# A change to a kernel

A Trainium2 kernel in raw Bass. Each change is traced through the code before it is run; then its result is given, and at the end why.

## The inputs

From the reference program:

~~~python
D_MODEL = 1024
BATCH = 1
SEQ = 1024
DEPTH = 1
N_META = 16
EPS = 1e-6
ATT_HEADS = 8
Q_LORA = 384
KV_LORA = 256
QK_NOPE = 128
QK_ROPE = 64
V_HEAD = 128
ROPE_THETA = 10000.0
ATT_WIDTH = ATT_HEADS * V_HEAD
Q_BLOCK = 128
SSM_HEADS = 16
SSM_HEAD_DIM = 64
SSM_WIDTH = SSM_HEADS * SSM_HEAD_DIM
SSM_GROUPS = 2
SSM_HEADS_PER_GROUP = SSM_HEADS // SSM_GROUPS
SSM_STATE = 128
CONV_K = 4
CHUNK = 128
CONV_DIM = SSM_WIDTH + 2 * SSM_GROUPS * SSM_STATE
MIX_WIDTH = ATT_WIDTH + SSM_WIDTH
D_FF = 4 * D_MODEL
IN_SPLITS = (Q_LORA, KV_LORA, QK_ROPE, SSM_WIDTH, CONV_DIM, SSM_HEADS)
IN_WIDTH = sum(IN_SPLITS)
IN_OFFSETS = tuple(int(v) for v in np.cumsum(IN_SPLITS)[:-1])
kernel_name = "hymba_mla_ssd_sandwich_layer"
_drawn_inputs = setup_inputs
def setup_inputs(seed: int = 0) -> dict:
    key = jax.random.key(seed)
    ks = jax.random.split(key, 24)
    f32 = jnp.float32
    def nrm(k, shape, fan_in):
        return jax.random.normal(k, shape, f32) * (fan_in ** -0.5)
    def gain(k, shape):
        return 1.0 + 0.05 * jax.random.normal(k, shape, f32)
    dt0 = jnp.exp(jax.random.uniform(ks[10], (DEPTH, SSM_HEADS), f32) * (jnp.log(0.1) - jnp.log(0.001)) + jnp.log(0.001))
    return {
        "x": jax.random.normal(ks[0], (BATCH, SEQ, D_MODEL), f32),
        "meta_tokens": jax.random.normal(ks[1], (N_META, D_MODEL), f32),
        "norm_mix_pre": gain(ks[2], (DEPTH, D_MODEL)),
        "w_in": nrm(ks[3], (DEPTH, D_MODEL, IN_WIDTH), D_MODEL),
        "q_a_norm": gain(ks[4], (DEPTH, Q_LORA)),
        "w_q_up": nrm(ks[5], (DEPTH, Q_LORA, ATT_HEADS * (QK_NOPE + QK_ROPE)), Q_LORA),
        "kv_a_norm": gain(ks[6], (DEPTH, KV_LORA)),
        "w_kv_up": nrm(ks[7], (DEPTH, KV_LORA, ATT_HEADS * (QK_NOPE + V_HEAD)), KV_LORA),
        "conv_w": nrm(ks[8], (DEPTH, CONV_K, CONV_DIM), CONV_K),
        "conv_b": 0.01 * jax.random.normal(ks[9], (DEPTH, CONV_DIM), f32),
        "dt_bias": dt0 + jnp.log(-jnp.expm1(-dt0)),
        "a_log": jnp.log(jax.random.uniform(ks[11], (DEPTH, SSM_HEADS), f32, 1.0, 16.0)),
        "d_skip": gain(ks[12], (DEPTH, SSM_HEADS)),
        "ssm_norm": gain(ks[13], (DEPTH, SSM_WIDTH)),
        "w_out": nrm(ks[14], (DEPTH, MIX_WIDTH, D_MODEL), MIX_WIDTH),
        "norm_mix_post": gain(ks[15], (DEPTH, D_MODEL)),
        "norm_mlp_pre": gain(ks[16], (DEPTH, D_MODEL)),
        "w_mlp_up": nrm(ks[17], (DEPTH, D_MODEL, D_FF), D_MODEL),
        "w_mlp_down": nrm(ks[18], (DEPTH, D_FF, D_MODEL), D_FF),
        "norm_mlp_post": gain(ks[19], (DEPTH, D_MODEL)),
    }
def setup_inputs(seed=0):
    import zlib
    import numpy as np
    out = dict(_drawn_inputs(seed))
    spreads = {}
    factors = {'q_a_norm': 8.0, 'kv_a_norm': 8.0, 'conv_b': 39.329, 'd_skip': 8.0, 'ssm_norm': 8.0}
    for name, (base, spread) in spreads.items():
        noise = np.random.default_rng([zlib.crc32(name.encode()), seed]).standard_normal(out[name].shape)
        drawn = base * np.exp(spread * noise) if base else spread * noise
        out[name] = __import__('jax').numpy.asarray(drawn.astype(out[name].dtype))
    for name, factor in factors.items():
        out[name] = (out[name] * factor).astype(out[name].dtype)
    return out
~~~

## The kernel

This version passes the check below. Parts that the changes do not touch are left out, as marked.

~~~python
import numpy as np
import concourse.bass as bass
from concourse import mybir
F32 = mybir.dt.float32
F32R = mybir.dt.float32r
BF16 = mybir.dt.bfloat16
ALU = mybir.AluOpType
ACT = mybir.ActivationFunctionType
AX = mybir.AxisListType
P = 128
D = 1024
SEQ = 1024
# ... lines 13 to 15 left out
NT = SEQ // P
QL, KVL, ROPE, NOPE, VH = 384, 256, 64, 128, 128
HEADS = 8
SSMW, GROUPS, STATE, SH, SHD = 1024, 2, 128, 16, 64
CONVW = SSMW + 2 * GROUPS * STATE
DFF = 4096
# ... lines 22 to 26 left out
RING = 16
# ... lines 28 to 31 left out
        self.nc, self.of = nc, {}
# ... lines 33 to 38 left out
        self.of = {n: s for n, s in self.of.items() if n in keep}
# ... lines 40 to 52 left out
PARAM = {}
_at = 0
for _n, _w in (("pre", KD), ("mlp", KD), ("qa", QL // P), ("kva", KVL // P), ("convw", 4 * CONVW // P), ("convb", CONVW // P)):
    PARAM[_n] = _at
    _at += _w
NPARAM = _at
O_RING = 6144
# ... lines 60 to 63 left out
O_DCOL = O_DT - 64
# ... lines 65 to 67 left out
F_KEPT = ("A11", "A12", "A22", "S1", "S2", "S3", "S4")
# ... lines 69 to 73 left out
    k.nc, k.io, k.sem, m = nc, io, Sems(nc), Map(nc)
# ... lines 75 to 77 left out
    k.par, o = m.at("par", [P, NPARAM], F32, o)
# ... lines 79 to 123 left out
def cut_block(pool, k, fam, n, width, turn=0, by_stages=0, at=None):
    pool.wait_ge(k.sem(f"{fam}_landed{n % STAGES}"), 16 * (n // STAGES + 1) + by_stages)
    src = k.stage[:, n % STAGES, 0:width]
    slot = n % RING if at is None else at
    hi, lo = k.whi[:, slot, 0:width], k.wlo[:, slot, 0:width]
# ... lines 129 to 131 left out
def cut_hi(act, k, fam, n, at=None):
    act.wait_ge(k.sem(f"{fam}_landed{n % STAGES}"), 16 * (n // STAGES + 1))
    slot = n % RING if at is None else at
    act.activation(k.whi[:, slot, :], k.stage[:, n % STAGES, :], ACT.Copy).then_inc(k.sem(fam + "_hi"), 1)
def cut_lo(dve, k, fam, n, at=None):
    slot = n % RING if at is None else at
# ... lines 138 to 149 left out
    for n, (src, dst, name) in enumerate(((k.wq_f, k.wq, "a_q_in"), (k.wk_f, k.wk, "a_k_in"))):
# ... lines 151 to 153 left out
        a, hi, lo = (x[:, :, :].rearrange("p a b -> p (a b)") for x in (src, *dst))
# ... lines 155 to 159 left out
    a, hi, lo = (x[:, :, :, :].rearrange("p a u b -> p (a u b)") for x in (k.wv_f, *k.wv))
# ... lines 161 to 164 left out
def phase_norm(k):
    nc, sem, m, ps, io = k.nc, k.sem, k.map, k.ps, k.io
# ... lines 167 to 176 left out
    junk, _ = m.at("x_junk", [P, D], F32, o)
# ... lines 178 to 183 left out
    own_cols, _ = m.at("cols", [P, 2 * KD], F32, O_DCOL)
    k.dcol, k.wcol = own_cols[:, 0:KD], own_cols[:, KD:2 * KD]
    k.rrow, _ = m.at("r_row", [P, POS], F32, O_RROW)
# ... lines 187 to 283 left out
        for n, (bank, c0, w) in enumerate(RR):
# ... lines 285 to 288 left out
    def on_vector(dve):
        def stats():
            own = sem("rs1")
# ... lines 292 to 393 left out
        for bank, c0, w in RR:
# ... lines 395 to 408 left out
def rsqrt_after(dve, k, r, v, s, t, name, count, own, base=0):
# ... lines 410 to 445 left out
HEAD_USE = """
# ... lines 447 to 453 left out
def phase_project(k):
    nc, sem, m, ps, io, hT = k.nc, k.sem, k.map, k.ps, k.io, k.hT
# ... lines 456 to 465 left out
    xdT, _ = m.at("xdT", [P, 2, SEQ], F32, o - 8 * SEQ)
# ... lines 467 to 554 left out
            eng.wait_ge(sem("z_done"), NT * (c - 4))
# ... lines 556 to 597 left out
                sp.wait_ge(sem("xt2_out"), q + 1)
# ... lines 599 to 662 left out
                    pe.wait_ge(sem("xt2_out"), f)
# ... lines 664 to 747 left out
                mm.then_inc(sem("z_done"), 1)
                if g == 11:
                    dt_sums()
        pe.wait_ge(sem("xt2_out"), NXT)
        pe.wait_ge(sem("p_diff"), 2)
        pe.wait_ge(sem("z_done"), 2 * NT)
# ... lines 754 to 807 left out
    def on_scalar(act):
        def out_x(f, part):
            act.wait_ge(sem("x_turned"), 3 * f + part + 1)
            src = ps[:, 6, :].rearrange("p (a b) -> p a b", b=P) if part == 0 else ps[0:META, 6, 0:P]
            if f < KD:
                if part == 0 and f >= 2:
                    act.wait_ge(sem(f"xt_sent{f % 2}"), 32 * (f // 2))
                dst = xt[:, f % 2, 0:4, :] if part == 0 else xt[0:META, f % 2, NT, :]
                act.activation(dst, src, ACT.Copy).then_inc(sem(f"xt{part}_out"), 1)
            else:
                if f > KD:
                    act.wait_ge(sem("btm_sent" if part == 2 else "bt_sent"), 32 * (f - KD))
                dst = bt[0][:, 0:4, :] if part == 0 else bt[0][0:META, NT, :]
# ... lines 821 to 995 left out
            dve.tensor_scalar(cks[0:rows, t, :], ps[0:rows, t % 4, 0:KVL + ROPE], r_in[0:rows, t:t + 1], None, ALU.mult).then_inc(sem("ck_raw"), 1)
            dve.tensor_scalar(k.dt[0:rows, t, :], ps[0:rows, t % 4, KVL + ROPE:KVL + ROPE + SH], r_in[0:rows, t:t + 1], None, ALU.mult).then_inc(sem("ck_out"), 1)
        def scaled_z(g):
            dve.wait_ge(sem("z_done"), g + 1)
# ... lines 1000 to 1201 left out
    hi, lo = (x[:, q % 2, :, :].rearrange("p a b -> p (a b)") for x in k.wl)
    dve.tensor_tensor(lo, k.ps[:, bank, :], hi.bitcast(F32), ALU.subtract).then_inc(k.sem("s_wlo"), 1)
def phase_attend(k):
    nc, sem, m, ps, io = k.nc, k.sem, k.map, k.ps, k.io
# ... lines 1206 to 1227 left out
    both_at, _ = m.at("s_aT", [P, 2, 2, KD, P], F32R, o_prob - 2 * KD * P * 4)
# ... lines 1229 to 1252 left out
    def turn_bank(b, i, more=True):
# ... lines 1254 to 1259 left out
        c0, w = TC[c]
# ... lines 1261 to 1336 left out
        sp.wait_ge(sem("fresh"), 1)
# ... lines 1338 to 1376 left out
    def on_gpsimd(pool):
# ... lines 1378 to 1382 left out
        def weighted(p):
# ... lines 1384 to 1388 left out
            by = lambda x: x[:, t, 4 * j:4 * j + 4].unsqueeze(2).broadcast_to([P, 4, SHD])
# ... lines 1390 to 1416 left out
                pool.sem_clear(sem(FIRST_USE[-1])).then_inc(sem("fresh"), 1)
# ... lines 1418 to 1438 left out
        for e in range(2):
            if e:
                pool.wait_ge(sem("s_sel"), e)
            pool.tensor_tensor(k.sel[:, :, e, 64 * e:64 * e + 64], k.pick[:, :].bitcast(F32).unsqueeze(2).broadcast_to([P, 4, 64]),
                               k.zero[:, 0:4].unsqueeze(2).broadcast_to([P, 4, 64]), ALU.add).then_inc(sem("s_sel"), 1)
        pool.wait_ge(sem("p_xwhi"), 1)
        for g in range(GROUPS):
            own = slice(512 * g, 512 * g + 512)
            pool.tensor_tensor(k.xh0[1][0:META, own], xwm[:, own], k.xh0[0][0:META, own].bitcast(F32), ALU.subtract).then_inc(sem("p_xwlo"), 1)
        pool.wait_ge(sem("s_run_lo"), 1)
        for q in range(SH // 4):
            if q:
                pool.wait_ge(sem("s_run"), q)
            pool.tensor_tensor(k.run[0][:, 4 * q:4 * q + 4, :], k.turned[:, 0, :].bitcast(F32).unsqueeze(1).broadcast_to([P, 4, P]),
                               k.heads[:, 4 * q:4 * q + 4].unsqueeze(2).broadcast_to([P, 4, P]), ALU.mult).then_inc(sem("s_run"), 1)
# ... lines 1454 to 1459 left out
    def on_tensor(pe):
# ... lines 1461 to 1525 left out
        def turn(h, b, more=True):
# ... lines 1527 to 1617 left out
        pe.wait_ge(sem("fresh"), 1)
# ... lines 1619 to 1632 left out
    def on_scalar(act):
        def high(h, b, more=True):
            for i, (_, p0, np_) in of_block(b):
                act.wait_ge(sem("a_t"), NB * h + i + 1)
                act.activation(pT[0][:, p0:p0 + np_, P * (b % 4):P * (b % 4) + P],
                               ps[:, turn_bank(b, i, more), 0:P * np_].rearrange("p (a b) -> p a b", b=P), ACT.Copy).then_inc(sem("a_t_hi"), 1)
# ... lines 1639 to 1647 left out
        def piece(h, u, n, bank=None):
            act.wait_ge(sem("a_proj"), PIECES * h + n + 1)
            for src, dst in evacs(n, u, piece_bank(n) if bank is None else bank):
                act.activation(dst[0], src, ACT.Copy).then_inc(sem("a_e_hi"), 1)
        def values(i, n):
            act.wait_ge(sem("a_vproj"), VPIECES * i + n + 1)
            src, dst = evac_v(n)
            act.activation(dst[0], src, ACT.Copy).then_inc(sem("a_v_hi"), 1)
# ... lines 1656 to 1708 left out
        act.wait_ge(sem("fresh"), 1)
# ... lines 1710 to 1719 left out
    def on_vector(dve):
# ... lines 1721 to 1735 left out
        def low(h, b, more=True):
# ... lines 1737 to 1744 left out
        def piece(h, u, n, bank=None):
            e = evacs(n, u, piece_bank(n) if bank is None else bank)
            dve.wait_ge(sem("a_e_hi"), NE * h + n + 1)
            for src, dst in e:
                dve.tensor_tensor(dst[1], src, dst[0].bitcast(F32), ALU.subtract).then_inc(sem("a_e_lo"), 1)
        def values(i, n):
            dve.wait_ge(sem("a_v_hi"), VPIECES * i + n + 1)
            src, dst = evac_v(n)
            dve.tensor_tensor(dst[1], src, dst[0].bitcast(F32), ALU.subtract).then_inc(sem("a_v_lo"), 1)
# ... lines 1754 to 1824 left out
        dve.wait_ge(sem("fresh"), 1)
# ... lines 1826 to 1839 left out
GRP = 512
SUB = 256
FIRST_SUB, SUBS = GRP // SUB, DFF // SUB
FT = GRP // P
HALF = RING // 2
LAST = NT - 1
UP = 2 * FT
STEPS = 14
SLOTS = 8
def phase_rest(k):
    nc, sem, m, ps, io = k.nc, k.sem, k.map, k.ps, k.io
# ... lines 1851 to 1855 left out
    o_f1 = o
    o_acc = o_f1 + 8 * SEQ * 4
    slot = lambda n: O_RING + 4096 * n
    def plain(name, shape, o):
        return m.at(name, shape, F32, o)[0]
# ... lines 1861 to 1863 left out
    QA, QB, QC, QD = (plain("t_" + n, Q4, slot(4 + 2 * i)) for i, n in enumerate("abcd"))
    T1 = [x[:, 0:4, 512:1024] for x in HM]
    T2 = split("t2", Q4, slot(0), slot(2))
# ... lines 1867 to 1883 stand in the diff
    W_RAW = [plain(f"dw{i}_raw", [P, 512], x + 2048) for i, x in enumerate(O_W)]
# ... lines 1885 to 1894 stand in the diff
    def w_source(n):
        return room4[:, n % STAGES, :] if n >= FAR else k.stage[:, n % STAGES, :]
# ... lines 1897 to 1904 left out
    assert o <= o_f1
    o_gT = o_f1
# ... lines 1907 to 1909 left out
    assert o == o_acc
    eb, o = m.at("eb", [P, SSMW], F32, o + 320)
    mixs, o = m.at("mixs", [P, D], F32, o)
# ... lines 1913 to 1917 left out
    mix, o = m.at("m_mix", [P, 2, D], F32, o_xw)
    assert o <= o_acc
    wrow, _ = m.at("m_wrow", [P, D], F32, k.o_relu)
    junk, o = m.at("m_junk", [P, D], F32, o_gT)
# ... lines 1922 to 1929 left out
    h, o = m.at("m_h", [P, 2, D], F32, o_acc + 320)
    hn, o = m.at("m_hn", [P, 2, D], F32, o)
# ... lines 1932 to 1943 left out
    nth_mix = {x: i for i, x in enumerate(MIXES)}
    mix_half = {(t, c): 1 - c if (t, c) in ((LAST, 0), (LAST - 1, 1)) else c for t, c in MIXES}
    nth_half = {x: sum(mix_half[y] == mix_half[x] for y in MIXES[:i]) for i, x in enumerate(MIXES)}
    UNITS = [(0, 0), (1, 0), (0, 1), (1, 1)] + [(t, c) for t in range(2, NT - 2) for c in range(2)] + [(NT - 2, 0), (NT - 1, 0), (NT - 2, 1), (NT - 1, 1)]
    unit = {u: i for i, u in enumerate(UNITS)}
    FIRST_MM = {(0, 0): (0, 1), (1, 0): (6, 7), (0, 1): (5, 2), (1, 1): (4, 3)}
    def unit_banks(i):
        return FIRST_MM[UNITS[i]] if i < 4 else ((6, 7), (0, 1))[i % 2]
    FUSED = (0, 1, NT - 2, NT - 1)
# ... lines 1953 to 1955 left out
    stat = {x: i for i, x in enumerate(STATS)}
    up = io["w_mlp_up"][0].rearrange("(k p) (g n) -> g k p n", p=P, n=GRP)
    down = io["w_mlp_down"][0].rearrange("(g j p) (c n) -> g j c p n", p=P, j=FT, n=512)
    up_q = io["w_mlp_up"][0].rearrange("(i k p) (g e n) -> g e i p k n", i=2, p=P, e=2, n=P)
# ... lines 1960 to 1967 left out
    PRODUCTS = ("A11", "S1", "S2", "S4", "S3", "A12", "A22")
    MOVING = {"A11": B11, "S1": T1, "S2": T2, "S4": B22, "S3": T3, "A12": B21, "A22": T4}
# ... lines 1970 to 1978 stand in the diff
        return ps[:, 4 * (i % 2) + which, :]
    DOWN = (("A11", "B11"), ("A12", "B21"), ("S2", "T2"), ("S1", "T1"), ("S3", "T3"), ("S4", "B22"), ("A22", "T4"))
# ... lines 1981 to 1983 left out
    def nth_sum(q):
        return PAIRS * SUMMED.index(q // PAIRS) + q % PAIRS + 1
# ... lines 1986 to 1991 left out
    def on_sync(sp):
# ... lines 1993 to 2030 left out
        def store_h(t):
            sp.wait_ge(sem("m_h"), t + 1)
            sp.dma_start(rows(io["out"][0], t), h[:, t % 2, :]).then_inc(sem(f"m_sent{t % 2}"), 16)
# ... lines 2034 to 2102 left out
        def next_tile(t):
            if t < NT:
                sp.wait_ge(sem("m_mm"), used_before(t))
# ... lines 2106 to 2110 left out
        for t in range(NT):
            if t < 2:
                sp.wait_ge(sem("m_weighted"), t + 1)
# ... lines 2114 to 2118 left out
            if t + 2 < NT:
                if t >= 2:
                    load_mix(t + 2)
                sp.wait_ge(sem("m_hn"), t + 1)
                sp.wait_ge(sem(f"m_sent{t % 2}"), 16 * (t // 2 + 1))
                load_h(t + 2)
            if t == 0:
                up_blocks(0, STAGES)
# ... lines 2127 to 2136 stand in the diff
            for n in range(n0, n1):
                j, h = FIRST[n]
                if (j % 2, h) != (0, 1):
                    sp.wait_ge(sem("v_sq"), n + 1)
                    store_tile(j // 2, {(0, 0): "A11", (1, 0): "A12", (1, 1): "A22"}[j % 2, h], first_tile(n))
        def store_sums(g, done):
            for u, q in enumerate(("S1", "S2", "S3", "S4")):
                sp.wait_ge(sem("f_sum"), done + u + 1)
                store_tile(g, q, (fa if g != 1 else fb)[:, F_TILES.index(q), :])
        def down_f(q):
            p, g = q // PAIRS, q % PAIRS
            sp.dma_start(F_RAW[q % SLOTS][:, :], k.d_f[F_KEPT.index(DOWN[p][0]), g]).then_inc(sem(f"f_in{q % SLOTS}"), 16)
# ... lines 2149 to 2153 left out
            sp.dma_start(W_RAW[q % SLOTS][:, :], down_q[g, j, c]).then_inc(sem(f"w_in{q % SLOTS}"), 16)
        sp.wait_ge(sem("v_cut"), HALF - EARLY)
# ... lines 2156 to 2181 stand in the diff
                sp.wait_ge(sem("v_up"), UP + 7 * i + 3)
                for q in range(4, 6):
                    down_f(q)
                    down_w(q)
                sp.wait_ge(sem("v_up"), UP + 7 * i + 5)
# ... lines 2187 to 2207 stand in the diff
            store_tile(g, "S4", ftile("S4"))
        for q in range(SLOTS, ALL):
            sp.wait_ge(sem("d_used"), q - SLOTS + 1)
            if q == PAIRS - 2:
                sp.wait_ge(sem("f_sent"), 16 * len(F_KEPT) * (PAIRS - 1))
            down_f(q)
            down_w(q)
            if q == 3 * PAIRS:
                sp.dma_start(e_wrow[:, :], io["norm_mlp_post"][0].partition_broadcast(P)).then_inc(sem("e_w_in"), 16)
                sp.dma_start(e_h[:, :], rows(io["out"][0], LAST)).then_inc(sem("m_h_in0"), 16)
# ... lines 2218 to 2221 left out
        for c in (1, 0):
            sp.wait_ge(sem("e_half"), 2 - c)
            sp.dma_start(half(rows(io["out"][0], LAST), c), c_low[:, 3, c, :]).then_inc(sem("m_sent0"), 16)
        sp.wait_ge(sem("e_sent"), 16 * LAST)
        sp.wait_ge(sem("m_sent0"), 16 * NT // 2 + 32)
    def on_gpsimd(pool):
# ... lines 2228 to 2235 left out
        def chunk(t):
# ... lines 2237 to 2246 left out
            if t == 1:
                for q in range(SH // 4):
                    pool.tensor_tensor(run[1][:, 4 * q:4 * q + 4, :], k.turned[:, 1, :].bitcast(F32).unsqueeze(1).broadcast_to([P, 4, P]),
                                       k.heads[:, 4 * q:4 * q + 4].unsqueeze(2).broadcast_to([P, 4, P]), ALU.mult).then_inc(sem("s_run1"), 1)
# ... lines 2251 to 2257 left out
        def early_cut(n):
            pool.wait_ge(sem(f"v_landed{n % STAGES}"), 16)
            src, hi, lo = k.stage[:, n, :], early[:, n, 0, :], early[:, n, 1, :]
            pool.tensor_tensor(src, src, col(k, "mlp", n).broadcast_to([P, 512]), ALU.mult).then_inc(sem("e_step"), 1)
            pool.wait_ge(sem("e_step"), 2 * n + 1)
            pool.tensor_tensor(hi, src, k.zero[:, 0:1].broadcast_to([P, 512]), ALU.add).then_inc(sem("e_step"), 1)
            pool.wait_ge(sem("e_step"), 2 * n + 2)
            pool.tensor_tensor(lo, src, hi.bitcast(F32), ALU.subtract).then_inc(sem("e_cut"), 1)
# ... lines 2266 to 2295 stand in the diff
            pool.wait_ge(sem("v_sq"), count)
            pool.tensor_tensor(at("S1"), at("A21"), at("A22"), ALU.add).then_inc(own, 1)
            pool.wait_ge(own, base + 1)
            pool.tensor_tensor(at("S2"), at("S1"), at("A11"), ALU.subtract).then_inc(own, 1)
# ... lines 2300 to 2316 stand in the diff
            for g in range(PAIRS // 2 * u, PAIRS // 2 * u + PAIRS // 2):
                pool.tensor_tensor(t1buf[:, g, :], b12buf[:, g, :], t1buf[:, g, :], ALU.subtract).then_inc(sem("d_t1"), 1)
# ... lines 2319 to 2334 left out
        for u in range(2):
            pool.wait_ge(sem(f"m_sent{u}"), 16 * NT // 2)
        for t in range(LAST):
            pool.wait_ge(sem("e_scaled"), t + 1)
            pool.dma_start(rows(io["out"][0], t), whole_row(c_top if t < 4 else c_low, t % 4), accum_op=ALU.add).then_inc(sem("e_sent"), 16)
    def on_tensor(pe):
# ... lines 2341 to 2456 left out
        def mm_unit(i):
# ... lines 2458 to 2483 left out
            mm.then_inc(sem("m_mm"), 1)
        def turn(t):
            pe.wait_ge(sem("m_hn"), t + 1)
            if t < 2:
                pe.wait_ge(sem("m_add"), 4)
            else:
                pe.wait_ge(sem("m_lo"), 2 * t - 2)
            for c in range(2):
# ... lines 2492 to 2494 left out
                mm.then_inc(sem("m_turned"), 1)
        def up_bank(n):
            j, h = FIRST[n]
            at = slice(512 * h, 512 * h + 512)
            if n < FT:
                pe.wait_ge(sem("m_add"), len(UNITS) - 1 + n // 2)
            for kk in range(KD):
# ... lines 2502 to 2509 left out
                if n == UP - 1 and kk == 3:
                    mm.then_inc(sem("m_mm"), 1)
            mm.then_inc(sem("v_up"), 1)
        def product(i, n):
# ... lines 2514 to 2517 left out
            if q == "A11":
                pe.wait_ge(sem("v_sq"), (6, 8)[i] if i < 2 else UP + 4 * (i - 1))
            if i == 0 and q in ("S1", "S2", "S3", "A22"):
                pe.wait_ge(sem("x_tlo"), 2 * ("S1", "S2", "S3", "A22").index(q) + 2)
# ... lines 2522 to 2525 left out
            fresh, last = q in ("A11", "S1", "A12"), q in ("S4", "A12", "A22")
# ... lines 2527 to 2530 left out
            mm.then_inc(sem("v_up"), 1)
# ... lines 2532 to 2541 left out
        def down_products():
            pe.wait_ge(sem("fresh"), 2)
            for p in range(len(DOWN)):
                if p == 0:
                    pe.wait_ge(sem("v_sq"), UP + 4 * (STEPS - 1))
                elif p == 1:
                    pe.wait_ge(sem("v_sq"), UP + 4 * STEPS)
# ... lines 2549 to 2579 left out
        pe.wait_ge(sem("m_lo"), 2 * FT)
# ... lines 2581 to 2585 left out
        for n in range(3, UP):
            if n == FT:
                pe.wait_ge(sem("m_lo"), 2 * NT)
# ... lines 2589 to 2593 left out
    def on_scalar(act):
# ... lines 2595 to 2696 left out
        def scaled(t):
            i = stat[2, t]
            act.wait_ge(sem("m_rs"), 5 * i + 5)
            if t >= 2:
                act.wait_ge(sem("m_turned"), 2 * t - 2)
            act.activation(hn[:, t % 2, :], h[:, t % 2, :], ACT.Copy, scale=r[:, i:i + 1]).then_inc(sem("m_hn"), 1)
        def high_tile(t):
            if t == 0:
                act.wait_ge(sem("s_sent"), 32 * NT)
            for c in range(2):
                act.wait_ge(sem("m_turned"), 2 * t + c + 1)
                act.activation(HM[0][:, 4 * c:4 * c + 4, P * t:P * t + P], ps[:, TURN_BANKS[t % 2][c], :].rearrange("p (a b) -> p a b", b=P),
                               ACT.Copy).then_inc(sem("m_hi"), 1)
        def up_cuts(n0, n1):
            for n in range(n0, n1):
                act.wait_ge(sem(f"v_landed{n % STAGES}"), 16 * (n // STAGES + 1))
                act.activation(k.whi[:, n - EARLY, :], k.stage[:, n % STAGES, :], ACT.Copy, scale=col(k, "mlp", n)).then_inc(sem("v_hi"), 1)
        def first_relu(n):
            act.wait_ge(sem("v_up"), n + 1)
            act.activation(first_tile(n), ps[:, FIRST_BANK[n], :], ACT.Relu).then_inc(sem("v_relu"), 1)
# ... lines 2717 to 2722 left out
        scaled(0)
        square(2, 1)
        root(2, 1)
        scaled(1)
        for t in range(2, NT - 2):
# ... lines 2728 to 2732 left out
            scaled(t)
        high_tile(NT - 4)
        act.wait_ge(sem("m_mm"), unit[NT - 1, 0] + 1)
# ... lines 2736 to 2741 left out
        scaled(NT - 2)
# ... lines 2743 to 2746 left out
        scaled(NT - 1)
        def table_high(n, c):
            x, src = TABLES[n]
            if n == 2:
                act.wait_ge(sem("x_tlo"), 2 + c + 1)
# ... lines 2752 to 2761 stand in the diff
        def relu(i, n):
            q, bank, with_kept = RESULTS[n]
            if n == 0:
                act.wait_ge(sem("f_sent"), 16 * len(F_KEPT) * (FIRST_SUB + i - 1))
            if with_kept is None:
                act.wait_ge(sem("v_up"), UP + 7 * i + 7)
            else:
                act.wait_ge(sem("x_sum"), 3 * i + n + 1)
            act.activation(ftile(q), sub_bank(i, bank), ACT.Relu).then_inc(sem("v_relu"), 1)
# ... lines 2771 to 2780 stand in the diff
        for c in range(2):
            table_high(0, c)
        first_relu(7)
        for n in range(1, 4):
            for c in range(2):
                table_high(n, c)
            if n == 1:
# ... lines 2788 to 2802 stand in the diff
            act.wait_ge(sem(f"f_in{s}"), 16 * (q // SLOTS + 1))
            act.activation(F_AT[s][0][:, :], F_RAW[s][:, :], ACT.Copy).then_inc(sem("d_fhi"), 1)
# ... lines 2805 to 2813 left out
        def keep(p, bank, dst):
            act.wait_ge(sem("d_used"), PAIRS * (p + 1))
            for t in range(4):
                act.activation(dst(t), ps[:, bank + t, :], ACT.Copy).then_inc(sem("d_keep"), 1)
        act.wait_ge(sem("fresh"), 2)
        count_e = [0]
        def row_square(src, width, t, column):
# ... lines 2821 to 2823 left out
            act.activation(e_junk[:, 0:width], src, ACT.Square, accum_out=ss[:, column:column + 1]).then_inc(sem("e_sq"), 1)
        for q in range(ALL):
            if q == PAIRS + SLOTS + 1:
                act.wait_ge(sem("f_sent"), 16 * len(F_KEPT) * (PAIRS - 1))
# ... lines 2828 to 2830 left out
            if q == 4 * PAIRS + SLOTS + 1:
                keep(3, LOW, lambda t: c_low[:, t, 1, :])
            if 5 * PAIRS + SLOTS + 2 <= q < 5 * PAIRS + SLOTS + 6:
# ... lines 2834 to 2836 left out
                row_square(c_low[:, t, 1, :], 512, t, 8 + t)
            if 6 * PAIRS + SLOTS + 2 <= q < 6 * PAIRS + SLOTS + 6:
                t = q - (6 * PAIRS + SLOTS + 2)
                act.wait_ge(sem("d_add"), 8 + t + 1)
                row_square(whole_row(c_top, t), D, t, t)
            down_high(q)
        def root(n, own):
            act.wait_ge(sem("e_v"), n + 1)
            act.activation(s_[:, own], v[:, own], ACT.Sqrt).then_inc(sem("e_root"), 1)
# ... lines 2846 to 2850 left out
    def on_vector(dve):
# ... lines 2852 to 2859 left out
        def skipped(t, q):
# ... lines 2861 to 2863 left out
            for e in range(2):
                own = slice(64 * e, 64 * e + 64)
                dst = y[own, t % 2, 2 * P * q:2 * P * q + 2 * P].rearrange("p (r l) -> p r l", l=P)
                src = ps[own, 2 + q % 2, :].rearrange("p (r e l) -> p r e l", r=2, e=2)[:, :, e, :]
# ... lines 2868 to 2945 left out
        def add(i):
            t, c = UNITS[i]
            dve.wait_ge(sem("m_mm"), i + 1)
# ... lines 2949 to 2956 left out
        def stats(q, t):
# ... lines 2958 to 2960 left out
            rsqrt_before(dve, k, v[:, one_of], ss[:, one_of], 1.0 / D, "m_v", 1)
# ... lines 2962 to 2965 left out
        def low_tile(t):
            for c in range(2):
                dve.wait_ge(sem("m_hi"), 2 * t + c + 1)
                hi, lo = (x[:, 4 * c:4 * c + 4, P * t:P * t + P] for x in HM)
                dve.tensor_tensor(lo, ps[:, TURN_BANKS[t % 2][c], :].rearrange("p (a b) -> p a b", b=P), hi.bitcast(F32),
                                  ALU.subtract).then_inc(sem("m_lo"), 1)
        def up_cuts(n0, n1):
            for n in range(n0, n1):
                dve.wait_ge(sem("v_hi"), n + 1 - EARLY)
                dve.scalar_tensor_tensor(k.wlo[:, n - EARLY, :], k.stage[:, n % STAGES, :], col(k, "mlp", n), k.whi[:, n - EARLY, :].bitcast(F32),
                                         ALU.mult, ALU.subtract).then_inc(sem("v_cut"), 1)
        def first_square(n):
            dve.wait_ge(sem("v_relu"), n + 1)
# ... lines 2979 to 2985 stand in the diff
            for c in range(2):
                part = slice(2 * c, 2 * c + 2)
                if n:
                    dve.wait_ge(sem("x_tstep"), 2 * n + c - 1)
                x, y = whole(*a, c) if b is None else (a[:, part, :], b[:, part, :])
                dve.tensor_tensor(dst[:, part, :], x, y, op).then_inc(sem("x_tstep"), 1)
# ... lines 2992 to 2994 left out
            dve.wait_ge(sem("x_thi"), 2 * n + c + 1)
            dve.tensor_tensor(x[1][:, part, :], src[:, part, :], x[0][:, part, :].bitcast(F32), ALU.subtract).then_inc(sem("x_tlo"), 1)
# ... lines 2997 to 3003 stand in the diff
            dve.wait_ge(sem("v_up"), UP + 7 * i + 4 + n)
            dve.tensor_tensor(sub_bank(i, bank), sub_bank(i, X if bank == V else bank), kept_at[:, with_kept, :], ALU.add).then_inc(sem("x_sum"), 1)
        def squared(i, n):
            q, bank, with_kept = RESULTS[n]
            dve.wait_ge(sem("v_relu"), UP + 4 * i + n + 1)
            dve.tensor_tensor(ftile(q), sub_bank(i, bank), ftile(q), ALU.mult).then_inc(sem("v_sq"), 1)
        def summed_tile(i, n):
            dst, a, b, op, need = (("S1", "A21", "A22", ALU.add, 2), ("S2", "S1", "A11", ALU.subtract, 3), ("S3", "A11", "A21", ALU.subtract, 3),
                                   ("S4", "A12", "S2", ALU.subtract, 4))[n]
            dve.wait_ge(sem("v_sq"), UP + 4 * i + need)
            if dst in ("S2", "S4"):
                dve.wait_ge(sem("f_sum"), UP + 4 * i + (1 if dst == "S2" else 2))
# ... lines 3016 to 3036 stand in the diff
            dve.wait_ge(sem("m_add"), unit[t, 1] + 1)
            if t == 0:
                dve.wait_ge(sem("m_w_in"), 16)
            if t >= 2:
                dve.wait_ge(sem("m_turned"), 2 * t - 2)
            dve.tensor_tensor(hn[:, t % 2, :], mix[:, t % 2, :], wrow[:, :], ALU.mult).then_inc(sem("m_weighted"), 1)
        def fused(t):
            i = stat[1, t]
            dve.wait_ge(sem("m_weighted"), FUSED.index(t) + 1)
# ... lines 3046 to 3077 left out
        low_tile(NT - 3)
        stats(2, NT - 2)
        add(unit[NT - 1, 1])
# ... lines 3081 to 3104 stand in the diff
        for c in range(2):
            table_low(0, c)
        first_square(7)
# ... lines 3108 to 3110 left out
        for i in range(STEPS):
# ... lines 3112 to 3121 left out
        dve.wait_ge(sem("fresh"), 2)
        def added(p, bank, dst, kept_by):
            dve.wait_ge(sem("d_used"), PAIRS * (p + 1))
            dve.wait_ge(sem("d_keep"), kept_by)
            for t in range(4):
                dve.tensor_tensor(dst(t), ps[:, bank + t, :], dst(t), ALU.add).then_inc(sem("d_add"), 1)
        for q in range(ALL):
            if q == 2 * PAIRS + SLOTS + 1:
                added(1, LOW, lambda t: c_top[:, t, 0, :], 4)
            if q == 5 * PAIRS + SLOTS + 1:
                added(4, TOP, lambda t: c_low[:, t, 1, :], 12)
# ... lines 3133 to 3135 left out
        def row_rsqrt(n, own):
            rsqrt_after(dve, k, r[:, own], v[:, own], s_[:, own], t_[:, own], "e_root", n + 1, "e_rs", 5 * n)
# ... lines 3138 to 3140 left out
        rsqrt_before(dve, k, v[:, top], ss[:, top], 1.0 / D, "e_v", 1)
        low_v = v[:, 8:12]
        rsqrt_before(dve, k, low_v, ss[:, 8:12], 1.0 / D, "e_half_v", 1)
        row_rsqrt(0, top)
        for t in range(4):
            row = whole_row(c_top, t)
            dve.scalar_tensor_tensor(row, row, r[:, t:t + 1], e_wrow[:, :], ALU.mult, ALU.mult).then_inc(sem("e_scaled"), 1)
        dve.tensor_tensor(c_low[:, 3, 1, :], c_low[:, 3, 1, :], half(e_wrow, 1), ALU.mult).then_inc(sem("e_last"), 1)
        dve.wait_ge(sem("e_half_v"), 1)
        for t in range(4):
            own = slice(4 + t, 5 + t)
            dve.wait_ge(sem("e_sq"), 8 + t + 1)
            dve.scalar_tensor_tensor(v[:, own], ss[:, own], 1.0 / D, v[:, 8 + t:9 + t], ALU.mult, ALU.add).then_inc(sem("e_v"), 1)
            if t < 3:
                row_rsqrt(t + 1, own)
                dve.scalar_tensor_tensor(c_low[:, t, 0, :], ps[:, TOP + t, :], r[:, own], half(e_wrow, 0), ALU.mult, ALU.mult).then_inc(sem("e_part"), 1)
                dve.scalar_tensor_tensor(c_low[:, t, 1, :], c_low[:, t, 1, :], r[:, own], half(e_wrow, 1), ALU.mult, ALU.mult).then_inc(sem("e_scaled"), 1)
            else:
                dve.tensor_tensor(c_low[:, 3, 0, :], ps[:, TOP + 3, :], half(e_wrow, 0), ALU.mult).then_inc(sem("e_last"), 1)
                row_rsqrt(t + 1, own)
                dve.wait_ge(sem("e_last"), 2)
                dve.wait_ge(sem("m_h_in0"), 16 * NT // 2 + 16)
                for c in (1, 0):
                    dve.scalar_tensor_tensor(c_low[:, 3, c, :], c_low[:, 3, c, :], r[:, own], half(e_h, c), ALU.mult, ALU.add).then_inc(sem("e_half"), 1)
    return on_sync, on_gpsimd, on_tensor, on_scalar, on_vector
def build(nc, io):
# ... lines 3167 to 3170 left out
    k.sem.share(HEAD_USE, DOWN_USE)
# ... lines 3172 to 3174 left out
    with nc.Block() as block:
        @block.sync
        def _(sp):
# ... lines 3178 to 3182 left out
        def _(pool):
# ... lines 3184 to 3188 left out
        def _(pe):
# ... lines 3190 to 3194 left out
        def _(act):
# ... lines 3196 to 3200 left out
        def _(dve):
# ... lines 3202 to 3230 left out
def _declare(nc, arrays):
    io = {n: nc.dram_tensor(n, a.shape, mybir.dt.from_np(a.dtype), kind="ExternalInput").ap() for n, a in arrays.items()}
    io["out"] = nc.dram_tensor("out", (1, SEQ, D), F32, kind="ExternalOutput").ap()
# ... lines 3234 to 3242 left out
~~~

## The check

Each version is built for the chip and then run in the instruction-level simulator with its race detector on. The run must end, and the outputs must be finite and agree with the reference within bounds. A version can fail by a data race, a semaphore race, a deadlock, NaN or inf, wrong values, a read of memory that it has not written, or a refusal by the build. The simulator fills memory that was never written with NaN and refuses most reads of bytes that still belong to an earlier tile. The race detector takes semaphore waits and drains, with what follows from them, as order. Queue order serves between TensorE's matmuls and transposes, except in the row-tile case below; on another engine it does not order a compute instruction's write after an earlier compute instruction's read, whatever the distance. It also counts as data races, when nothing orders them, two engines on one PSUM bank and 32-partition quadrant, reads included; two matmuls from different row tiles of one tiling mode into one bank and quadrant; and two Pool instructions in which different Q7 cores both read or both write the same 16 partitions, the cores being counted from each operand's start partition. A wait on an engine's compute instruction covers its earlier compute instructions. Most reads of SBUF or PSUM bytes last written under another tensor's name are refused, padding included.

## Change 1, to the kernel above

~~~diff
--- before.py
+++ after.py
@@ -1867,17 +1867,23 @@
     T3 = split("t3", Q4, slot(4), slot(6))
     T4 = split("t4", Q4, slot(10), slot(8))
     TABLES = ((T1, QD), (T2, QA), (T3, QB), (T4, QC))
+    o_landing = o_acc
+    o_mats1 = o_acc + 8192
+    O_FA, O_FB = o_f1 + 8 * 2048, o_f1
     O_MATS = ({"A12": slot(12), "S2": slot(13), "S3": slot(14), "S4": slot(15), "A11": O_STAGE, "A22": O_STAGE + 4096, "S1": k.o_relu},
-              {q: o_acc + 4096 * i for i, q in enumerate(("A11", "A12", "S1", "S2", "S3", "S4", "A22"))})
+              {"S1": o_mats1, "S2": o_mats1 + 4096, "A11": o_mats1 + 8192, "A12": o_mats1 + 12288, "S3": o_mats1 + 16384,
+               "S4": O_FB + 6144, "A22": O_FB + 10240})
     mats = [{q: pair(f"w{q}_{u}", [P, 4, P], x)[0] for q, x in O_MATS[u].items()} for u in range(2)]
-    raws = [{q: plain(f"r{q}_{u}", [P, 4, P], x + 2048) for q, x in O_MATS[u].items()} for u in range(2)]
-    o_mats_end = o_acc + 7 * 4096
-    O_FA, O_FB = o_f1 + 8 * 2048, o_f1
+    sums = [{q: plain(f"r{q}_{u}", [P, 4, P], x + 2048) for q, x in O_MATS[u].items()} for u in range(2)]
+    QUARTERS = {"A11": (0, 0), "A12": (0, 1), "A21": (1, 0), "A22": (1, 1)}
+    landing = {q: plain(f"land{q}", [P, 4, P], o_landing + 2048 * i) for i, q in enumerate(QUARTERS)}
+    first_in = {q: sums[0]["S3" if q == "A21" else q] for q in QUARTERS}
+    o_mats_end = o_mats1 + 5 * 4096
     fa, fb = plain("fa", [P, 8, 512], O_FA), plain("fb", [P, 8, 512], O_FB)
     kept_at = plain("f_kept", [P, 3, 512], O_FB)
     o_set0 = slot(12)
-    O_F = [o_set0, o_set0 + 4096, o_set0 + 8192, O_FB + 6144, slot(0), slot(1), slot(3), slot(5)]
-    O_W = [o_set0 + 12288, o_set0 + 16384, o_set0 + 20480, O_FB + 10240, o_mats_end, slot(2), slot(4), slot(6)]
+    O_F = [o_set0, o_set0 + 4096, o_set0 + 8192, o_landing, slot(0), slot(1), slot(3), slot(5)]
+    O_W = [o_set0 + 12288, o_set0 + 16384, o_set0 + 20480, o_landing + 4096, o_mats_end, slot(2), slot(4), slot(6)]
     F_AT = [pair(f"df{i}_", [P, 512], x)[0] for i, x in enumerate(O_F)]
     F_RAW = [plain(f"df{i}_raw", [P, 512], x + 2048) for i, x in enumerate(O_F)]
     W_AT = [pair(f"dw{i}_", [P, 512], x)[0] for i, x in enumerate(O_W)]
@@ -1885,10 +1891,10 @@
     t1buf = plain("d_t1", [P, PAIRS, 512], O_R)
     b12buf = plain("d_b12", [P, PAIRS, 512], O_R + PAIRS * 2048)
     c_top = plain("c_top", [P, 4, 2, 512], O_FA)
-    c_low = plain("c_low", [P, 4, 2, 512], o_acc)
-    e_wrow = plain("e_wrow", [P, D], o_acc + 16384)
-    e_junk = plain("e_junk", [P, D], o_acc + 16384 + 4096)
-    e_h = plain("e_h", [P, D], o_acc + 16384 + 8192)
+    c_low = plain("c_low", [P, 4, 2, 512], o_mats1)
+    e_wrow = plain("e_wrow", [P, D], o_mats1 + 16384)
+    e_junk = plain("e_junk", [P, D], O_FB + 6144)
+    e_h = plain("e_h", [P, D], O_FB + 10240)
     run, state, sth, es = k.run, k.state, k.sth, k.es
     room4, _ = m.at("w_last", [P, STAGES, 512], F32, O_R)
     FAR = 2 * RING - STAGES
@@ -1970,9 +1976,12 @@
     X, Y, Z, V = 0, 1, 2, 3
     BANK_OF = {"A11": X, "S1": Y, "S2": X, "S4": Y, "S3": X, "A12": Z, "A22": X}
     RESULTS = (("A21", Y, 2), ("A22", V, 1), ("A11", Z, 0), ("A12", X, None))
-    HIGHS = ("A11", "S1", "S2", "S3", "A12", "S4", "A22")
-    LOWS = {"A11": ("x_plo", 0), "S1": ("x_plo", 1), "S2": ("x_plo", 2), "S4": ("x_plo", 3), "S3": ("x_dlo", 0), "A12": ("x_dlo", 1), "A22": ("x_dlo", 2)}
+    HIGHS = ("A22", "S1", "A11", "S2", "S3", "A12", "S4")
+    RAW_NEED = {"A22": 3, "S1": 3, "A11": 4, "S2": 5, "S3": 6, "A12": 8, "S4": 8}
+    LOWS = {"A11": ("x_plo", 0), "S1": ("x_plo", 1), "S2": ("x_plo", 2), "S4": ("x_plo", 3), "A22": ("x_dlo", 0), "S3": ("x_dlo", 1), "A12": ("x_dlo", 2)}
     EACH_LOW = {"x_plo": 4, "x_dlo": 3}
+    def unsplit(i, q):
+        return sums[i % 2][q] if q[0] == "S" else first_in[q] if i == 0 else landing[q]
     def ftile(q):
         return fa[:, F_TILES.index(q), :]
     def sub_bank(i, which):
@@ -2127,10 +2136,8 @@
             if t == NT - 4:
                 up_blocks(STAGES, 2 * STAGES)
         def load_quarter(i, q):
-            e, half_k = {"A11": (0, 0), "A12": (0, 1), "S3": (1, 0), "A22": (1, 1)}[q]
-            if i >= 2:
-                sp.wait_ge(sem("v_up"), UP + 7 * (i - 2) + PRODUCTS.index(q) + 1)
-            sp.dma_start(raws[i % 2][q][:, :, :], up_q[FIRST_SUB + i, e, half_k]).then_inc(sem(f"x_q{i % 2}"), 16)
+            e, half_k = QUARTERS[q]
+            sp.dma_start(unsplit(i, q)[:, :, :], up_q[FIRST_SUB + i, e, half_k]).then_inc(sem("x_q1" if i else "x_q0"), 16)
         def store_tile(g, q, src):
             sp.dma_start(k.d_f[F_KEPT.index(q), g], src).then_inc(sem("f_sent1" if g == 1 else "f_sent"), 16)
         def store_first(n0, n1):
@@ -2156,26 +2163,24 @@
         load_quarter(0, "A11")
         load_quarter(0, "A22")
         sp.wait_ge(sem("m_mm"), len(UNITS))
-        load_quarter(0, "S3")
+        load_quarter(0, "A21")
         load_quarter(0, "A12")
+        for u in range(2):
+            sp.wait_ge(sem(f"m_sent{u}"), 16 * NT // 2)
+        for q in ("A21", "A22", "A11", "A12"):
+            load_quarter(1, q)
         store_first(0, 6)
         store_sums(1, 0)
-        sp.wait_ge(sem("v_up"), UP)
-        for u in range(2):
-            sp.wait_ge(sem(f"m_sent{u}"), 16 * NT // 2)
-        for q in ("S3", "A22", "A11", "A12"):
-            load_quarter(1, q)
         store_first(6, 8)
         store_sums(0, 4)
         for i in range(STEPS):
             g = FIRST_SUB + i
             done = UP + 4 * i
-            more = i + 2 < STEPS
-            if more:
-                load_quarter(i + 2, "A11")
             if i == STEPS - 1:
                 sp.wait_ge(sem("fresh"), 2)
                 sp.wait_ge(sem("v_up"), UP + 7 * i)
+                sp.wait_ge(sem("x_plo"), 4 * STEPS)
+                sp.wait_ge(sem("x_dlo"), 3 * STEPS)
                 for q in range(4):
                     down_f(q)
                     down_w(q)
@@ -2187,21 +2192,22 @@
                 for q in range(6, SLOTS):
                     down_f(q)
                     down_w(q)
-            if more:
-                load_quarter(i + 2, "S3")
+            if i + 2 < STEPS:
+                sp.wait_ge(sem("x_plo"), 4 * (i + 1) + 1)
+                load_quarter(i + 2, "A21")
+                load_quarter(i + 2, "A11")
+                sp.wait_ge(sem("x_dlo"), 3 * (i + 1) + 3)
+                load_quarter(i + 2, "A22")
+                load_quarter(i + 2, "A12")
             sp.wait_ge(sem("v_sq"), done + 2)
             store_tile(g, "A22", ftile("A22"))
             sp.wait_ge(sem("f_sum"), done + 1)
             store_tile(g, "S1", ftile("S1"))
-            if more:
-                load_quarter(i + 2, "A12")
             sp.wait_ge(sem("v_sq"), done + 3)
             store_tile(g, "A11", ftile("A11"))
             for u, q in ((1, "S2"), (2, "S3")):
                 sp.wait_ge(sem("f_sum"), done + u + 1)
                 store_tile(g, q, ftile(q))
-            if more:
-                load_quarter(i + 2, "A22")
             sp.wait_ge(sem("v_sq"), done + 4)
             store_tile(g, "A12", ftile("A12"))
             sp.wait_ge(sem("f_sum"), done + 4)
@@ -2266,30 +2272,41 @@
         for t in range(2, NT - 2):
             early_cut(t - 2)
             residual(t)
-        def weights(i):
-            w, own = raws[i % 2], sem("x_raw")
-            def scaled(q):
-                c0 = PARAM["mlp"] + (4 if q in ("A12", "A22") else 0)
-                by = k.par[:, c0:c0 + 4].unsqueeze(2).broadcast_to([P, 4, P])
-                pool.tensor_tensor(w[q][:, :, :], w[q][:, :, :], by, ALU.mult).then_inc(own, 1)
-            def combined(dst, a, b, op, need):
-                pool.wait_ge(own, 8 * i + need)
-                pool.tensor_tensor(w[dst][:, :, :], w[a][:, :, :], w[b][:, :, :], op).then_inc(own, 1)
-            pool.wait_ge(sem(f"x_q{i % 2}"), 64 * (i // 2) + 64)
-            scaled("S3")
-            scaled("A22")
+        def weights_begun(i):
+            own = sem("x_raw")
+            if i:
+                pool.wait_ge(sem("x_q1"), 64 * i)
+            else:
+                pool.wait_ge(sem("x_q0"), 64)
+            if i == 1:
+                pool.wait_ge(sem("m_turned"), 2 * NT)
             if i >= 2:
                 pool.wait_ge(sem("v_up"), UP + 7 * (i - 1))
-            combined("S1", "S3", "A22", ALU.add, 2)
-            scaled("A11")
-            combined("S2", "S1", "A11", ALU.subtract, 4)
-            combined("S3", "A11", "S3", ALU.subtract, 5)
-            scaled("A12")
-            combined("S4", "A12", "S2", ALU.subtract, 7)
+            scaled(i, "A21")
+            scaled(i, "A22")
+            pool.wait_ge(own, 8 * i + 2)
+            pool.tensor_tensor(sums[i % 2]["S1"][:, :, :], unsplit(i, "A21")[:, :, :], unsplit(i, "A22")[:, :, :], ALU.add).then_inc(own, 1)
+            scaled(i, "A11")
+            pool.wait_ge(own, 8 * i + 4)
+            pool.tensor_tensor(sums[i % 2]["S2"][:, :, :], sums[i % 2]["S1"][:, :, :], unsplit(i, "A11")[:, :, :], ALU.subtract).then_inc(own, 1)
+        def scaled(i, q):
+            c0 = PARAM["mlp"] + 4 * QUARTERS[q][1]
+            by = k.par[:, c0:c0 + 4].unsqueeze(2).broadcast_to([P, 4, P])
+            pool.tensor_tensor(unsplit(i, q)[:, :, :], unsplit(i, q)[:, :, :], by, ALU.mult).then_inc(sem("x_raw"), 1)
+        def weights_ended(i):
+            own = sem("x_raw")
+            if i == 1:
+                pool.wait_ge(sem("v_up"), UP)
+                pool.wait_ge(sem("f_sent1"), 16 * len(F_KEPT))
+            pool.wait_ge(own, 8 * i + 5)
+            pool.tensor_tensor(sums[i % 2]["S3"][:, :, :], unsplit(i, "A11")[:, :, :], unsplit(i, "A21")[:, :, :], ALU.subtract).then_inc(own, 1)
+            scaled(i, "A12")
+            pool.wait_ge(own, 8 * i + 7)
+            pool.tensor_tensor(sums[i % 2]["S4"][:, :, :], unsplit(i, "A12")[:, :, :], sums[i % 2]["S2"][:, :, :], ALU.subtract).then_inc(own, 1)
             for q in ("A11", "S1", "S2", "S4"):
                 pool.wait_ge(sem("x_hi"), 7 * i + HIGHS.index(q) + 1)
                 hi, lo = mats[i % 2][q]
-                pool.tensor_tensor(lo[:, :, :], w[q][:, :, :], hi[:, :, :].bitcast(F32), ALU.subtract).then_inc(sem("x_plo"), 1)
+                pool.tensor_tensor(lo[:, :, :], unsplit(i, q)[:, :, :], hi[:, :, :].bitcast(F32), ALU.subtract).then_inc(sem("x_plo"), 1)
         def first_sums(f, count, base):
             own = sem("f_sum")
             at = lambda q: f[:, F_TILES.index(q), :]
@@ -2300,17 +2317,22 @@
             pool.tensor_tensor(at("S3"), at("A11"), at("A21"), ALU.subtract).then_inc(own, 1)
             pool.wait_ge(own, base + 2)
             pool.tensor_tensor(at("S4"), at("A12"), at("S2"), ALU.subtract).then_inc(own, 1)
-        pool.wait_ge(sem("m_mm"), len(UNITS))
-        pool.wait_ge(sem("m_weighted"), len(FUSED))
-        pool.wait_ge(sem("m_hn"), NT)
-        for n in HEAD_USE[:-1]:
-            pool.sem_clear(sem(n))
-        pool.sem_clear(sem(HEAD_USE[-1])).then_inc(sem("fresh"), 1)
-        weights(0)
+        weights_begun(0)
+        weights_ended(0)
+        weights_begun(1)
         first_sums(fb, 6, 0)
         first_sums(fa, 8, 4)
-        for i in range(1, STEPS):
-            weights(i)
+        weights_ended(1)
+        for i in range(2, STEPS):
+            if i == 4:
+                pool.wait_ge(sem("m_mm"), len(UNITS))
+                pool.wait_ge(sem("m_weighted"), len(FUSED))
+                pool.wait_ge(sem("m_hn"), NT)
+                for n in HEAD_USE[:-1]:
+                    pool.sem_clear(sem(n))
+                pool.sem_clear(sem(HEAD_USE[-1])).then_inc(sem("fresh"), 1)
+            weights_begun(i)
+            weights_ended(i)
         pool.wait_ge(sem("fresh"), 2)
         for u in range(2):
             pool.wait_ge(sem(f"t_in{u}"), 16 * PAIRS)
@@ -2752,10 +2774,10 @@
             if n == 3:
                 act.wait_ge(sem("x_tlo"), c + 1)
             act.activation(x[0][:, 2 * c:2 * c + 2, :], src[:, 2 * c:2 * c + 2, :], ACT.Copy).then_inc(sem("x_thi"), 1)
-        def weights_high(i, names):
+        def weights_high(i, *names):
             for q in names:
-                act.wait_ge(sem("x_raw"), 8 * i + {"A11": 4, "S1": 3, "S2": 5, "S3": 6, "A12": 8, "S4": 8, "A22": 8}[q])
-                act.activation(mats[i % 2][q][0][:, :, :], raws[i % 2][q][:, :, :], ACT.Copy).then_inc(sem("x_hi"), 1)
+                act.wait_ge(sem("x_raw"), 8 * i + RAW_NEED[q])
+                act.activation(mats[i % 2][q][0][:, :, :], unsplit(i, q)[:, :, :], ACT.Copy).then_inc(sem("x_hi"), 1)
         def kept(i, n):
             act.wait_ge(sem("v_up"), UP + 7 * i + n + 1)
             act.activation(kept_at[:, n, :], sub_bank(i, BANK_OF[PRODUCTS[n]]), ACT.Copy).then_inc(sem("x_kept"), 1)
@@ -2771,10 +2793,12 @@
         first_relu(0)
         first_relu(1)
         high_tile(NT - 2)
-        weights_high(0, HIGHS)
         first_relu(2)
         high_tile(NT - 1)
-        for n in range(3, 7):
+        weights_high(0, *HIGHS[:4])
+        first_relu(3)
+        weights_high(0, *HIGHS[4:])
+        for n in range(4, 7):
             first_relu(n)
         act.wait_ge(sem("x_tstep"), 16)
         act.wait_ge(sem("m_mm"), len(UNITS) + 1)
@@ -2788,15 +2812,20 @@
                 act.wait_ge(sem("f_sent1"), 16 * len(F_KEPT))
             kept(0, n - 1)
         for i in range(STEPS):
+            more = i + 1 < STEPS
             if i:
-                for n in range(3):
-                    kept(i, n)
-            if i + 1 < STEPS:
-                weights_high(i + 1, HIGHS[:4])
-            relu(i, 0)
-            if i + 1 < STEPS:
-                weights_high(i + 1, HIGHS[4:])
-            for n in range(1, 4):
+                kept(i, 0)
+            if more:
+                weights_high(i + 1, "A22", "S1", "A11")
+            if i:
+                kept(i, 1)
+            if more:
+                weights_high(i + 1, "S2", "S3")
+            if i:
+                kept(i, 2)
+            if more:
+                weights_high(i + 1, "A12", "S4")
+            for n in range(4):
                 relu(i, n)
         def down_high(q):
             s, p, g = q % SLOTS, q // PAIRS, q % PAIRS
@@ -2979,7 +3008,7 @@
             dve.tensor_tensor(first_tile(n), ps[:, FIRST_BANK[n], :], first_tile(n), ALU.mult).then_inc(sem("v_sq"), 1)
         def whole(i, h, c):
             return [x[:, 4 * i + 2 * c:4 * i + 2 * c + 2, 512 * h:512 * h + 512].bitcast(F32) for x in HM]
-        TABLE_STEPS = ((QA, (1, 1), None, ALU.add), (QB, (0, 1), None, ALU.add), (QC, (0, 0), None, ALU.add), (QD, QB, QC, ALU.subtract),
+        TABLE_STEPS = ((QC, (0, 0), None, ALU.add), (QA, (1, 1), None, ALU.add), (QB, (0, 1), None, ALU.add), (QD, QB, QC, ALU.subtract),
                        (QB, QA, QB, ALU.subtract), (QA, QB, QC, ALU.add), (QC, (1, 0), None, ALU.add), (QC, QC, QA, ALU.subtract))
         def table_step(n):
             dst, a, b, op = TABLE_STEPS[n]
@@ -2997,7 +3026,7 @@
         def weight_low(i, q):
             dve.wait_ge(sem("x_hi"), 7 * i + HIGHS.index(q) + 1)
             hi, lo = mats[i % 2][q]
-            dve.tensor_tensor(lo[:, :, :], raws[i % 2][q][:, :, :], hi[:, :, :].bitcast(F32), ALU.subtract).then_inc(sem("x_dlo"), 1)
+            dve.tensor_tensor(lo[:, :, :], unsplit(i, q)[:, :, :], hi[:, :, :].bitcast(F32), ALU.subtract).then_inc(sem("x_dlo"), 1)
         def total(i, n):
             q, bank, with_kept = RESULTS[n]
             dve.wait_ge(sem("x_kept"), 3 * i + with_kept + 1)
@@ -3016,21 +3045,19 @@
             dve.tensor_tensor(ftile(dst), ftile(a), ftile(b), op).then_inc(sem("f_sum"), 1)
         def up_sub(i):
             more = i + 1 < STEPS
+            if more:
+                weight_low(i + 1, "A22")
+                weight_low(i + 1, "S3")
+                weight_low(i + 1, "A12")
             total(i, 0)
+            total(i, 1)
             squared(i, 0)
-            if more:
-                weight_low(i + 1, "S3")
-            total(i, 1)
             squared(i, 1)
             summed_tile(i, 0)
-            if more:
-                weight_low(i + 1, "A12")
             total(i, 2)
             squared(i, 2)
             summed_tile(i, 1)
             summed_tile(i, 2)
-            if more:
-                weight_low(i + 1, "A22")
             squared(i, 3)
             summed_tile(i, 3)
         def weighted(t):
@@ -3081,24 +3108,25 @@
         weighted(NT - 1)
         stats(1, NT - 1)
         fused(NT - 1)
+        dve.wait_ge(sem("m_mm"), len(UNITS))
+        table_step(0)
         stats(2, NT - 1)
         first_square(0)
         first_square(1)
         low_tile(NT - 2)
         first_square(2)
         low_tile(NT - 1)
+        dve.wait_ge(sem("m_lo"), 2 * NT)
+        table_step(1)
         first_square(3)
-        dve.wait_ge(sem("m_lo"), 2 * NT)
-        table_step(0)
-        table_step(1)
-        for q in ("S3", "A12", "A22"):
+        table_step(2)
+        for q in ("A22", "S3", "A12"):
             weight_low(0, q)
-        table_step(2)
+        table_step(3)
         first_square(4)
-        table_step(3)
         table_step(4)
+        table_step(5)
         first_square(5)
-        table_step(5)
         table_step(6)
         first_square(6)
         table_step(7)
~~~

### Trace

1. The hunks, in diff order.
   - Layout: `landing` takes four 2048-byte quarters at `o_acc`. `mats[1]` moves to `o_mats1 = o_acc + 8192`, with S4 and A22 at `O_FB`. `raws` becomes `sums`. `O_F[3]`, `O_W[3]`, `c_low`, `e_wrow`, `e_junk` and `e_h` move.
   - `HIGHS`, `RAW_NEED`, `LOWS` and `unsplit` set a new order and new sources.
   - Sync: `load_quarter` writes `unsplit(i, q)` on `x_q0`/`x_q1`. Step 1 loads move ahead of `store_first(0, 6)`, and their `v_up >= UP` goes. Steady loads wait on `x_plo`/`x_dlo`.
   - Pool: `weights` splits into begun and ended. The `m_mm`, `m_weighted` and `m_hn` waits and the semaphore clears move from before step 0 to `i == 4`.
   - Scalar: `weights_high` is reordered around `first_relu`, `kept` and `relu`.
   - Vector: `TABLE_STEPS` is rotated, and `weight_low` moves to the top of `up_sub`.

2. Steady reuse of `landing`, for trip i = 0, loading step 2. Sync waits `x_plo >= 5`, the A11 low part of step 1. Pool's S1, S2 and S3 of step 1 come earlier on Pool, and that low part waited `x_hi` for A11. So A21 and A11 are free.
   `x_dlo >= 6` is the A12 low part. Its hi waited `x_raw` 16, which is S4, so A22 and A12 are free too. A middle trip shifts the same numbers by 4 and 3. The last loads are for step 13, at i = 11, after `x_plo >= 49` and `x_dlo >= 39`.

3. Can `x_q1` be met by mixed batches? The wait is `64 * i`. Batch i+1 is issued only after an `x_plo` of step i, which follows Pool's wait for 64·i. One batch is in flight at a time. The last value is 832.

4. The `x_raw` order within a step is A21 1, A22 2, S1 3, A11 4, S2 5, S3 6, A12 7, S4 8. `RAW_NEED` asks A22 3, S1 3, A11 4, S2 5, S3 6, A12 8, S4 8. Each is at or above its producer. `HIGHS` matches Scalar's emission order, and the `LOWS` indices match Pool's and Vector's orders. In step 0, A21 shares bytes with `sums[0]["S3"]`. S3 is written in place after count 5, and S1 has read A21 by count 3.

5. Deadlock? Vector's `weight_low(i + 1, "A12")` needs Scalar's hi after `kept(i, 2)`, which needs only `v_up`. Pool needs `v_up` UP + 7i, which is step i−1 complete. Sync's loads for step i+1 come at trip i−1, after stores needing only Vector's trip i−2. For step 1, Pool waits `f_sent1`. Those stores need `f_sum` 4, which `first_sums(fb, 6, 0)` gives earlier on Pool. No cycle appears in printed lines.

6. Step 1 parts inside `fb` (S4 at `O_FB + 6144`, A22 at `O_FB + 10240`): Pool waits `f_sent1 >= 16 * len(F_KEPT)` before S4. Scalar has the same wait printed ahead of a `kept(0, n - 1)`, before its step 1 highs. These bytes are covered.

7. Removed Pool waits, step 0. The gone lines are `m_mm >= len(UNITS)`, `m_weighted >= len(FUSED)` and `m_hn >= NT`. What did `m_weighted` guard? `wrow` is `[P, D]` F32 at `k.o_relu`, 4096 bytes. `O_MATS[0]["S1"]` is also `k.o_relu`, and its sum is at +2048, so S1 of step 0 overwrites `wrow[:, 512:1024]`.
   The last reader is Vector's `weighted(t)`, `dve.tensor_tensor(hn..., mix..., wrow[:, :], ALU.mult)`, whose last call is `weighted(NT - 1)`, giving `m_weighted` 4.

8. Does anything else order `weighted(7)` before Pool's S1? `weights_begun(0)` waits only `x_q0 >= 64`, then its own counts. The last two loads on `x_q0` are issued after `m_mm >= len(UNITS)`, a TensorE count. `weighted(7)` itself waits `m_add >= unit[7, 1] + 1`, and that add waits the same last `m_mm`. So both follow `m_mm` on separate paths. `m_sent` at 64 is waited only after the step 0 loads. `v_cut >= HALF - EARLY` is Vector work. No `up_cuts` is printed between `add(unit[NT - 1, 1])` and `weighted(NT - 1)`, nor after it up to `first_square(7)`. TensorE's first `up_bank` needs the cut blocks, so that count is met earlier.
   Pool's preceding `residual(t)` covers t = 2..5, not 7. DMA latency probably puts the write later, but a delay is not an order: the Trainium skill's architecture page says that engines run in parallel and synchronize only through semaphores. This stays open, and is a data race on the printed lines.

9. Removed `v_up >= UP` ahead of the step 1 loads. `h` is at `o_acc + 320` and holds two tiles of 4096 bytes, up to `o_acc + 8512`. Landing A21 is `o_acc + 4096..6144`, and A22 is `6144..8192`. Both lie on `h`.
   The remaining waits are `m_mm` and both `m_sent` at 64. `m_sent` says that the stores of `h` finished, and a store waits `m_h`. But Scalar reads `h` afterwards in `scaled(NT - 1)`: `act.activation(hn[...], h[:, t % 2, :], ...)`, after `m_rs` from `stats(2, NT - 1)`.

10. Does Sync see `m_hn` 8? Its printed wait `m_hn >= t + 1` is under `if t + 2 < NT`, so it stops at 6. On Vector, `fused(NT - 1)` precedes `stats(2, NT - 1)`, now with `table_step(0)` between, lengthening the gap. Nothing printed orders `scaled(6)` or `scaled(7)` before the DMA's writes. Sync lines 2114 to 2118 are left out, so this one could be closed there. Pool's `m_turned >= 2 * NT` guards Pool's writes, not the DMA's.

11. `TABLE_STEPS` rotation: QC first needs only `HM` quadrant (0, 0), tiles 0 to 3. Vector's own low tiles for them are earlier, but program order is not enough. TensorE's `up_bank(0)` waits `m_lo >= 2 * FT`, while Vector's printed wait here is `m_mm`. The highs read are Scalar's, and Vector waited `m_hi` for those tiles in `low_tile`. `whole` reads both hi and lo halves only if `HM` steps give that, and the closing wait for the lows may lie in omitted lines. QC's own bytes are not fully printed.

12. Down-phase moves: slot 3 goes to `landing` after `x_plo >= 56` and `x_dlo >= 42`, which cover its readers. `c_low` and `e_wrow` land on `mats[1]` after `d_used` counts, and TensorE has then passed step 13. `e_junk` follows `d_add`. The clears at `i == 4` precede `fresh` 2, which Sync, TensorE, Scalar, Vector and Pool all await.

13. Weighing. Steps 7 and 8 give a pair that no wait orders, whatever the schedule: Pool's step 0 S1 write against Vector's read of `wrow`. Steps 9 and 10 give a second of the same kind, the DMA into `landing` against Scalar's read of `h`. Both point to removed waits, and the race detector is the likely first to object. The forecast is a data race.

Verdict before the run: it fails with a data race (chance of passing: 9 in 100).

### Result

The version failed with a data race.

~~~text
RaceCondition: Single-core race (core 0)
WRITE(landA21_228) without proper synchronization with prior op READ(m_h_305) which is Activation instruction #728, but this WRITE is only synchronized with Activation instructions through #727. The current op is SDMA packets on HWDGE queue of SP (qSPDynamicHW) engines 0,1,2,3,4,5,6,7,8,9,10,11,12,13,14,15 (#635 on engine 0).
Prior Instruction I-13860 : ACT Activation wait:S[xt2_out]>=15 out=[dt.float32@m_junk_304_set:[[1024, 128], [1, 1024]], dt.float32@stat0_51_set+15:[[24, 128], [1, 1]]] in=[dt.float32@m_h_305_set+1024:[[2048, 128], [1, 1024]], 0, 1, 0] func=ActivationFunctionType.Square  update:S[xt2_out]++1
Current Instruction I-1377 :  SP DMACopy wait:S[z_done]>=64 out=[dt.float32@landA21_228_set:[[512, 128], [128, 4], [1, 128]]] in=[dt.float32@w_mlp_up_set+896:[[4096, 128], [524288, 4], [1, 128]]] queue=qSPDynamicHW mode=Copy oob_is_err=True cce_op=AluOpType.bypass single_packet=False ant_dge_precooked=True  update:S[ck_raw]+=16
~~~

## Trying a fix

Steps 9 and 10 found it: `landA21_228` overwrites `m_h_305`, offset 1024 being `h[:, 1, :]`; the unfinished read, #728, is tile 7's Square, before `scaled(NT - 1)`. Sync needs `m_hn` 8 in place of removed `v_up`. Steps 7 and 8's `wrow` slip needs `m_weighted` on Pool.

~~~diff
--- before.py
+++ after.py
@@ -2168,4 +2168,5 @@
         for u in range(2):
             sp.wait_ge(sem(f"m_sent{u}"), 16 * NT // 2)
+        sp.wait_ge(sem("m_hn"), NT)
         for q in ("A21", "A22", "A11", "A12"):
             load_quarter(1, q)
@@ -2285,4 +2286,6 @@
             scaled(i, "A21")
             scaled(i, "A22")
+            if i == 0:
+                pool.wait_ge(sem("m_weighted"), len(FUSED))
             pool.wait_ge(own, 8 * i + 2)
             pool.tensor_tensor(sums[i % 2]["S1"][:, :, :], unsplit(i, "A21")[:, :, :], unsplit(i, "A22")[:, :, :], ALU.add).then_inc(own, 1)
~~~

`scaled(NT - 1)` raises `m_hn` to 8 after Scalar's last reads of `h`; `m_weighted` 4 follows the last read of `wrow`. Neither producer needs the blocked loads or sums in printed lines. The clears at `i == 4` follow Sync's new wait, because Pool first needs step 2's loads on `x_q1`. `table_step(0)` follows `fused(NT - 1)`'s wait on `m_weighted`, likely covering the low tiles. Left-out lines may hide another race; passing is likelier. Chance of passing: 77 in 100.

The patched version passed the check.

The pass confirms that the patched version, not run on a chip, orders the landing write after Scalar's reads. `sp.wait_ge(sem("m_hn"), NT)` cures the fault and keeps the loads free of the wait on `v_up`, giving up their overlap with Scalar's reads of tile 7 in `h`, through `scaled(NT - 1)`. The cause's "needs `m_weighted` on Pool" is false: `x_q0` at 64 already follows `fused(7)`. "Tile 7's Square" rests on left-out lines.

## Why change 1 failed

In the passing kernel, `sp.wait_ge(sem("v_up"), UP)` protected `h`: TensorE's bank loop waits `m_lo >= 2 * NT`, the low tiles wait `m_hi`, and those highs follow `m_turned` and `m_hn`.

The deciding rule is in the Trainium skill's architecture page: engines run in parallel and synchronize only through semaphores. A chip could overwrite `h` before the Square reads it (not run).

The trace in hindsight. The cause ranked first was wrong; steps 9 and 10 decided it, with `scaled` named where the message names a Square.

Step 8, "So both follow `m_mm` on separate paths" and "is a data race on the printed lines", and step 13, "a pair that no wait orders", are false. Sync's `m_sent1 >= 64` needs `store_h(7)` issued, and no store is printed between `load_quarter(0, "A21")` and that wait, so the store precedes the load. `store_h(7)` waits `m_h >= 8`, which needs `fused(7)`, and that waits `m_weighted` 4. That `fused` raises `m_h` is inferred, because those lines are left out. `x_q0 >= 64` therefore covers `wrow`, and the patched version's wait on `m_weighted` repeats an order already there.

Step 10's doubt over left-out Sync lines is settled: they did not order the reader. Step 11 rested on left-out lines; the patched version's pass settles it for the simulator only.

To carry over. When a load is moved ahead of a wait, list every earlier access to the bytes it lands on, and check that the waits left order each one before the load: the compute reads too, not just the store that also read them.
